# A change to a kernel

A Trainium2 kernel in raw Bass for eight cores. Each change is traced through the code before it is run; then its result is given, and at the end why.

## The inputs

From the reference program:

~~~python
D_MODEL = 1024
BATCH = 2
SEQ = 8192
DEPTH = 1
MEM_LEN = 256
EPS = 1e-6
LRU_WIDTH = 512
LRU_BLOCKS = 8
LRU_BLOCK = LRU_WIDTH // LRU_BLOCKS
CONV_WIDTH = 4
LRU_C = 8.0
MLA_HEADS = 8
QK_NOPE = 64
QK_ROPE = 32
QK_HEAD = QK_NOPE + QK_ROPE
V_DIM = 64
Q_LORA = 256
KV_LORA = 128
MLA_WIDTH = MLA_HEADS * V_DIM
ROPE_THETA = 10000.0
Q_BLOCK = 128
MIX_WIDTH = LRU_WIDTH + MLA_WIDTH
OFF_Y = LRU_WIDTH
OFF_CQ = 2 * LRU_WIDTH
OFF_CKV = OFF_CQ + Q_LORA
OFF_KR = OFF_CKV + KV_LORA
IN_COLS = OFF_KR + QK_ROPE
MEM_HEADS = 4
MEM_HEAD_DIM = 128
MEM_WIDTH = MEM_HEADS * MEM_HEAD_DIM
D_FF = 2816
FFN_CONV = 3
def setup_inputs(seed: int = 0) -> dict:
    key = jax.random.key(seed)
    ks = iter(jax.random.split(key, 40))
    f32 = jnp.float32
    def w(shape, fan_in):
        return jax.random.normal(next(ks), (DEPTH,) + shape, f32) * (fan_in ** -0.5)
    def gain(shape):
        return 1.0 + 0.05 * jax.random.normal(next(ks), (DEPTH,) + shape, f32)
    def bias(shape):
        return 0.01 * jax.random.normal(next(ks), (DEPTH,) + shape, f32)
    x = jax.random.normal(next(ks), (BATCH, SEQ, D_MODEL), f32)
    mem = jax.random.normal(next(ks), (BATCH, MEM_LEN, D_MODEL), f32)
    positions = jnp.broadcast_to(jnp.arange(SEQ, dtype=jnp.int32)[None, :], (BATCH, SEQ))
    u = jax.random.uniform(next(ks), (DEPTH, 2, LRU_WIDTH), f32, 0.9, 0.999)
    s = u ** (1.0 / LRU_C)
    lru_lambda = jnp.log(s) - jnp.log1p(-s)
    return {
        "x": x,
        "mem": mem,
        "positions": positions,
        "attn_norm": gain((D_MODEL,)),
        "w_in": w((D_MODEL, IN_COLS), D_MODEL),
        "lru_conv_w": w((2, CONV_WIDTH, LRU_WIDTH), CONV_WIDTH),
        "lru_conv_b": bias((2, LRU_WIDTH)),
        "lru_w_a": w((2, LRU_BLOCKS, LRU_BLOCK, LRU_BLOCK), LRU_BLOCK),
        "lru_b_a": bias((2, LRU_WIDTH)),
        "lru_w_i": w((2, LRU_BLOCKS, LRU_BLOCK, LRU_BLOCK), LRU_BLOCK),
        "lru_b_i": bias((2, LRU_WIDTH)),
        "lru_lambda": lru_lambda,
        "q_a_norm": gain((Q_LORA,)),
        "w_uq": w((Q_LORA, MLA_HEADS * QK_HEAD), Q_LORA),
        "kv_a_norm": gain((KV_LORA,)),
        "w_ukv": w((KV_LORA, MLA_HEADS * (QK_NOPE + V_DIM)), KV_LORA),
        "mla_q_norm": gain((QK_HEAD,)),
        "mla_k_norm": gain((QK_HEAD,)),
        "lru_out_norm": gain((LRU_WIDTH,)),
        "mla_out_norm": gain((MLA_WIDTH,)),
        "w_out": w((MIX_WIDTH, D_MODEL), MIX_WIDTH),
        "mem_attn_norm": gain((D_MODEL,)),
        "mem_norm": gain((D_MODEL,)),
        "w_mem_q": w((D_MODEL, MEM_WIDTH), D_MODEL),
        "w_mem_kv": w((D_MODEL, 2 * MEM_WIDTH), D_MODEL),
        "mem_q_norm": gain((MEM_HEAD_DIM,)),
        "mem_k_norm": gain((MEM_HEAD_DIM,)),
        "w_mem_o": w((MEM_WIDTH, D_MODEL), MEM_WIDTH),
        "ffn_norm": gain((D_MODEL,)),
        "w_up": w((D_MODEL, 2 * D_FF), D_MODEL),
        "ffn_conv_w": w((FFN_CONV, 2 * D_FF), FFN_CONV),
        "ffn_conv_b": bias((2 * D_FF,)),
        "w_down": w((D_FF, D_MODEL), D_FF),
    }
~~~

## The kernel

This version passes the check below. Parts that the changes do not touch are left out, as marked.

~~~python
import numpy as np
from contextlib import ExitStack
import concourse.bass as bass
import concourse.mybir as mybir
from concourse.bass_utils import run_bass_kernel_spmd
F32 = mybir.dt.float32
BF16 = mybir.dt.bfloat16
I32 = mybir.dt.int32
AF = mybir.ActivationFunctionType
ALU = mybir.AluOpType
EPS = 1e-6
D = 1024
DFF = 2816
MEM = 256
class Signal:
    def __init__(self, st, nc, name, known, seen):
        self.s = st.enter_context(nc.semaphore("s_" + name))
        self.n = 0
        self.known = known.get(name, {})
        self.seen = seen.setdefault(name, {})
    def tick(self, *name):
        self.n += 1
        self.seen[name] = self.n
        return 1
    def tick16(self, *name):
        self.n += 16
        self.seen[name] = self.n
        return 16
    def at(self, *name):
        return self.known[name] if self.known else 1
def ffn_windows(CH):
    nw = -(-CH // 510)
    if CH % 512 == 0 and CH >= 512:
        nw = max(nw, 1)
    base = CH // nw
    rem = CH - base * nw
    sizes = [base + (1 if i < rem else 0) for i in range(nw)]
    starts = [sum(sizes[:i]) for i in range(nw)]
    return list(zip(starts, sizes))
# ... lines 40 to 42 left out
    def add(name, n):
        nonlocal c
        o[name] = (c, n)
        c += n
# ... lines 47 to 71 left out
PPL = pp_layout()
def build(CH):
    known = {}
    _write(CH, {}, known)
    return _write(CH, known, {})
def _write(CH, known, seen):
    NB = CH // 512
    NKEY = 4 * CH
    NKT = NKEY // 128
    NKB = NKEY // 512
    NOWN = CH + 2
    NTL = CH // 128
    WINS = ffn_windows(CH)
    nc = bass.Bass("TRN2", target_bir_lowering=False)
    def din(name, shape, dt=F32):
        return nc.dram_tensor(name, list(shape), dt, kind="ExternalInput").ap()
# ... lines 88 to 106 left out
    out_d = nc.dram_tensor("out", [CH, D], F32, kind="ExternalOutput").ap()
    with ExitStack() as st:
        ASZ = 53200
        arena = st.enter_context(nc.sbuf_tensor("arena", [128, ASZ], F32))
        psum = st.enter_context(nc.psum_tensor("psum", [128, 8 * 512], F32))
        ps = [psum[:, 512 * i:512 * (i + 1)] for i in range(8)]
        def sig(name):
            return Signal(st, nc, name, known, seen)
        regs = [[0, ASZ]]
        def words(n):
            for r in regs:
                if r[1] - r[0] >= n:
                    r[0] += n
                    return r[0] - n
            raise AssertionError(("no room in SBUF", n, regs))
        def f32(n):
            o = words(n)
            return arena[:, o:o + n]
        def bf(n):
            m = (n + 1) // 2
            o = words(m)
            return arena[:, o:o + m].bitcast(BF16)[:, 0:n]
        PP = f32(PPL["_n"])
        def ppc(name, i=0, rows=slice(0, 128)):
            o = PPL[name][0]
            return PP[rows, o + i:o + i + 1]
        CONST = f32(8)
# ... lines 134 to 136 left out
        GKS = CONST[:, 3:4]
        GQS = CONST[:, 4:5]
        NEGH = f32(8)
        POSH = f32(8)
        IDF = f32(128)
        IDENT = bf(128)
        ONESB = bf(128)
        ONESF = f32(128)
        LP = f32(192)
        lam_o, flg_o, ba_o, bi_o = (PPL[n][0] for n in ("lam", "flg", "ba", "bi"))
        fwo, fbo = PPL["fw"][0], PPL["fb"][0]
        CAR = f32(64)
        nt_o = regs[0][0]
        GBC = f32(D)
        NT_X = [f32(D) for _ in range(2)]
        NT_J = bf(D)
        NT_H = [bf(D) for _ in range(2)]
        NT_S = [f32(2) for _ in range(2)]
        POSB = [f32(512) for _ in range(2)]
# ... lines 156 to 159 left out
        RST = [f32(512) for _ in range(2)]
        CKSQ = bf(1024)
        LO3 = [x.rearrange("p k t -> p (k t)").bitcast(F32).rearrange("p (c t) -> p c t", c=4) for x in X3]
        U = RST
        regs[:] = [[nt_end, ASZ]]
        ckvn_o = regs[0][0]
        CKVN = bf(NKEY)
        KT = [bf(NKEY)]
# ... lines 168 to 172 left out
        QSTASH = KT[0].bitcast(F32)
# ... lines 174 to 179 left out
        LRB = f32(-(-(CH + 1) // -(-(CH + 1) // 512)))
# ... lines 181 to 184 left out
        xro_o = regs[0][0]
# ... lines 186 to 189 left out
        RSO = f32(NOWN)
        KRB = f32(512)
        ck_o = regs[0][0]
        CK = [f32(512) for _ in range(2)]
        LOSQ3 = arena[:, ck_o:ck_o + 1024].bitcast(BF16).rearrange("p (c t) -> p c t", c=4)
        XH3 = bf(8 * 2).rearrange("p (k t) -> p k t", k=8)
        XHSQ3 = bf(8 * 2).rearrange("p (k t) -> p k t", k=8)
        HE3 = f32(8).rearrange("p (c t) -> p c t", c=4)
        HESQ3 = bf(8).rearrange("p (c t) -> p c t", c=4)
        xr_o = regs[0][0]
        XR3 = [f32(4 * 515).rearrange("p (c t) -> p c t", c=4) for _ in range(2)]
        regs[0][0] = xr_o
        HF3 = bf(4 * (CH + 1)).rearrange("p (c t) -> p c t", c=4)
        STGX3 = arena[:, xro_o:xro_o + 8 * 672].rearrange("p (k c) -> p k c", k=8)
        STGY3 = arena[:, lru_o:lru_o + 8 * 768].rearrange("p (k c) -> p k c", k=8)
        regs[:] = [[keep_end, ASZ]]
        KM3 = bf(4 * MEM).rearrange("p (h t) -> p h t", h=4)
        VM3 = bf(2 * 512).rearrange("p (t c) -> p t c", t=2)
        hole_o = regs[0][0]
        oc_o = regs[0][0]
        OC = f32(1024)
        RK = [f32(NKT) for _ in range(2)]
        PHS, PH, OCH, OCR, GQK = f32(2 * NKT), bf(2 * NKT), f32(2), f32(2), f32(1)
        SQH = bf(2)
        SST, RTOK = f32(NTL + 1), f32(NTL + 1)
        wq_o = pass1_end
# ... lines 216 to 218 left out
        WUKV = bf(1024)
# ... lines 220 to 222 left out
        TAB = f32(NOWN)
# ... lines 224 to 226 left out
        KSQ = bf(NKEY)
# ... lines 228 to 230 left out
        QT = []
# ... lines 232 to 236 left out
        PT = [NT_X[i // 2].bitcast(BF16)[:, 1024 * (i % 2):1024 * (i % 2 + 1)] for i in range(4)]
        RB = GBC
        QAF, QE1, QE2 = (b.bitcast(F32) for b in (NT_J, NT_H[0], NT_H[1]))
        QRB = POSB[0]
        QDG = POSB[1]
        RQ = f32(4)
        SQQ = bf(512)
        SQO = bf(1024)
        WMQ3 = bf(8 * 512).rearrange("p (k c) -> p k c", k=8)
        DQM = [bf(512) for _ in range(2)]
# ... lines 247 to 251 left out
        MEMX = [f32(D) for _ in range(2)]
        regs[:] = [[xro_o, vv0_o]]
        GBM = f32(D)
# ... lines 255 to 259 left out
        XT = [arena[:, o:o + D] for o in xr_at]
# ... lines 261 to 271 left out
        DRB = [f32(512) for _ in range(2)]
        DRD = [f32(512) for _ in range(2)]
# ... lines 274 to 278 left out
        DSQ = [SQO[:, 512 * i:512 * i + 512] for i in range(2)]
# ... lines 280 to 283 left out
        ROUNDS = [4, 4, 4, 4, 4, 2]
        GP = 4
        NR = len(ROUNDS)
# ... lines 287 to 294 left out
        ECG = [NT_X[0][:, 0:512], NT_X[0][:, 512:1024], GBC[:, 0:512]]
        ECU = [NT_X[1][:, 0:512], NT_X[1][:, 512:1024], GBC[:, 512:1024]]
# ... lines 297 to 299 left out
        pos_in = [sig("pos_in%d" % i) for i in range(1)]
        p_mm, p_out, p_act, stash, q_tab = (sig(n) for n in ("p_mm", "p_out", "p_act", "stash", "q_tab"))
        wg_in = [sig("wg_in%d" % i) for i in range(2)]
        consts, ident, lp_act, lp = (sig(n) for n in ("consts", "ident", "lp_act", "lp"))
        n_sum, n_var, n_rstd, n_hb, n_tr, n_ht = (sig(n) for n in ("n_sum", "n_var", "n_rstd", "n_hb", "n_tr", "n_ht"))
        mk_mm, mk_sq, mk_ss, mk_rb, mk_done, mv_mm, mv_done = (sig(n) for n in ("mk_mm", "mk_sq", "mk_ss", "mk_rb", "mk_done", "mv_mm", "mv_done"))
        wx_in, wy_in, xh_in, wx_pad, wx, wy = (sig(n) for n in ("wx_in", "wy_in", "xh_in", "wx_pad", "wx", "wy"))
        wx2 = sig("wx2")
        xt_ld = [sig("xt_ld%d" % i) for i in range(2)]
        xsq, pj_mm, pj_out, nrm_mm, nrm_ln, nrm_rb, kvsq, krt, krsq, ckvn, cqn = (
            sig(n) for n in ("xsq", "pj_mm", "pj_out", "nrm_mm", "nrm_ln", "nrm_rb", "kvsq", "krt", "krsq", "ckvn", "cqn"))
        rope, sine, rtab, kr_e, car, halo = (sig(n) for n in ("rope", "sine", "rtab", "kr_e", "car", "halo"))
        conv, xcb, g_mm, g_t, g_e, g_s, g_i, g_b, scan, hf_out, lo_w, lo_sq, mixl, gelu, tap0 = (
            sig(n) for n in ("conv", "xcb", "g_mm", "g_t", "g_e", "g_s", "g_i", "g_b", "scan", "hf_out", "lo_w", "lo_sq", "mixl", "gelu", "tap0"))
        b_init, wqa, kt_rope = (sig(n) for n in ("b_init", "wqa", "kt_rope"))
        qk, ex, pv, acc_out, o_rec, o_mul, side = (sig(n) for n in ("qk", "ex", "pv", "acc_out", "o_rec", "o_mul", "side"))
        bk_mm, bk_sq, bk_ss, rk, bv_mm, bq_mm, bq_w, bq_ss, bq_rb, bq_pow, bq_bc, hs_mm, hs_ex, ho_mm, ho_w = (
            sig(n) for n in ("bk_mm", "bk_sq", "bk_ss", "rk", "bv_mm", "bq_mm", "bq_w", "bq_ss", "bq_rb", "bq_pow", "bq_bc", "hs_mm", "hs_ex", "ho_mm", "ho_w"))
        on_sq, on_ss, on_g, rtok, rsum, tailr = (sig(n) for n in ("on_sq", "on_ss", "on_g", "rtok", "rsum", "tailr"))
        wol_in, wom_in, cl_mm, cm_mm, cm_add = (sig(n) for n in ("wol_in", "wom_in", "cl_mm", "cm_mm", "cm_add"))
        xt_in = [sig("xt_in%d" % i) for i in range(4)]
        gb2_in, gb3_in, wmq_in, wmo_in = (sig(n) for n in ("gb2_in", "gb3_in", "wmq_in", "wmo_in"))
        dq_mm, dq_sq, dq_ss, dq_rb, dq, ds_mm, ds_ex, do_mm, dd_mm, d_rec, d_om, dm_mm, d_add, hnt = (
            sig(n) for n in ("dq_mm", "dq_sq", "dq_ss", "dq_rb", "dq", "ds_mm", "ds_ex", "do_mm", "dd_mm", "d_rec", "d_om", "dm_mm", "d_add", "hnt"))
        r1, r2, h1, h2, t1_mm, t1_out, t3_mm, t3_out, t3h_out = (
            sig(n) for n in ("r1", "r2", "h1", "h2", "t1_mm", "t1_out", "t3_mm", "t3_out", "t3h_out"))
# ... lines 326 to 330 left out
        KB = K1 + NB + 1
        NS = 3 * NB
        nwo = -(-(CH + 1) // 512)
        wsz = [(CH + 1) // nwo + (1 if i < (CH + 1) % nwo else 0) for i in range(nwo)]
        wins = [("slot", w // NB, w % NB, 512) for w in range(NS)]
        wins += [("fwd", 3, sum(wsz[:i]), wsz[i]) for i in range(nwo)]
        wins += [("bwd", 4, CH - sum(wsz[:i + 1]), wsz[i]) for i in range(nwo)]
        NL = len(wins)
        W0 = [0, NB, 2 * NB, NS, NS + nwo, NL]
        def blk(k):
            if k < K1:
                return "p", k // NB, k % NB * 512, 512
            if k < KB - 1:
                return "y", 3, (NB - 1 - (k - K1)) * 512, 512
            return "h", 3, CH, 2
        def units(k):
            return [("x", 0), ("x", 1), ("x", 2), ("x", 3), ("kv", 0), ("kr", 0)] if k < K1 else [
                ("y", 0), ("y", 1), ("y", 2), ("y", 3), ("cq", 0), ("cq", 1)]
        def x_of(k):
            return XH3 if k == KB - 1 else X3[k % 2]
        def tap_src(w, ct, tp):
            kind, _, t0, n = wins[w]
            if kind == "slot":
                return XR3[w % 2][:, ct, tp:tp + n]
            o = t0 + tp if kind == "fwd" else t0 + 6 - tp
            return XRO3[:, ct, o:o + n]
        def rstd_of(k):
            kind, s, t0, n = blk(k)
            return RST[k % 2][:, 0:n] if kind == "p" and s < 3 else RSO[:, t0:t0 + n]
        def norms(i):
            if 0 <= i + 1 < K1:
                yield "kv", i + 1
            elif K1 <= i + 1 < KB:
                yield "cq", i + 1
            if 0 <= i + 3 < K1 or i + 3 == KB - 1:
                yield "ss", i + 3
            if 0 <= i - 1 < NL and wins[i - 1][0] == "bwd":
                yield "lo", i - 1
            if i == NL + 1:
                yield "lo", NL
        A_ITERS = range(-5, NL + 3)
# ... lines 372 to 379 left out
        NP = CH // 1024
        NT_ALL = 8 * NP * NKT
# ... lines 382 to 410 left out
        def halo_steps(h):
            for j in range(hparts(h)):
                yield ("hq", h, j)
            yield None
            yield ("hs", h)
            yield None
            yield ("hx", h)
            yield None
            for j in range(hparts(h)):
                yield ("hp", h, j)
            yield None
            yield ("ho", h)
        def hparts(h):
            return 8 if h else 4
# ... lines 425 to 447 left out
        def attention_steps():
            for h in range(8):
# ... lines 450 to 452 left out
                for p in range(NP):
                    for t in range(NKT):
                        i = (h * NP + p) * NKT + t
                        Q = i // NKT
# ... lines 457 to 476 left out
        def last_side():
            order = [(NTL, 0), (NTL, 1)] + [(ti, half) for ti in range(NTL) for half in range(2)]
            room = 2 * NKT * NP // 2
            steps = [None] * (NP * NKT)
            first = NKT // 4
            for n, (ti, half) in enumerate(order):
                steps[first + n * (NP * NKT - first - 2) // len(order)] = ("cl", 7, ti, half)
            return steps
# ... lines 485 to 508 left out
        NU = 4 + NTL
        def unit(u):
            return (None, u, 2) if u < 4 else ((u - 4) // 4, u % 4, 512)
        def tile(ti):
            return (CH, 2, None) if ti == NTL else (ti * 128, 128, ti // 4)
# ... lines 514 to 546 left out
        def side_ready(pe, step):
            if side_before[step]:
                pe.wait_ge(side.s, side.at(*side_before[step]))
            else:
                pe.wait_ge(p_out.s, p_out.at("qn", nqb - 1))
        c_tiles = [(i * 128, 128) for i in range(NTL)] + [(CH, 2)]
        HS = 8 * NP * NKT - NP * NKT
        NW = len(WINS)
        E_ALL = 22 * NW
        def e_last(r):
            return (R0[r] + ROUNDS[r]) * NW - 1
        def e_steps():
            for r in range(NR + 1):
                downs = [("dn", r - 1, ti, half) for ti in range(NTL) for half in range(2)] if r else []
                ups = ROUNDS[r] * NW if r < NR else 0
                done = 0
                for k in range(ups):
                    yield ("up", r, k // NW, k % NW, R0[r] * NW + k)
                    while done < len(downs) and done < max(0, k - 1) * len(downs) // (ups - 2):
                        yield downs[done]
                        done += 1
                yield from downs[done:]
        def end_of_stage(e, no):
            e.drain().then_inc(stage_end.s, 1)
            e.wait_ge(stage_end.s, 5 * no)
        def tr_bank(i):
            return ps[6 + i % 2]
        def norm_sum(act, i, x, n):
            if i:
                act.wait_ge(n_sum.s, n_sum.at(i - 1))
            act.activation(out=NT_J[0:n], in_=x, func=AF.Square, accum_out=NT_S[i % 2][0:n, 0:1]).then_inc(n_sum.s, n_sum.tick(i))
        def norm_var(dve, i, n):
            dve.wait_ge(n_sum.s, n_sum.at(i))
            dve.tensor_scalar(out=NT_S[i % 2][0:n, 1:2], in0=NT_S[i % 2][0:n, 0:1], scalar1=1.0 / D, scalar2=EPS, op0=ALU.mult,
                              op1=ALU.add).then_inc(n_var.s, n_var.tick(i))
        def norm_scale(dve, i, x, n, gb):
            rs = NT_S[i % 2][0:n, 1:2]
            dve.wait_ge(n_rstd.s, n_rstd.at(i))
            if i >= 2:
                dve.wait_ge(n_tr.s, n_tr.at(i - 2))
            dve.scalar_tensor_tensor(out=NT_H[i % 2][0:n], in0=x, scalar=rs, in1=gb[0:n], op0=ALU.mult,
                                     op1=ALU.mult).then_inc(n_hb.s, n_hb.tick(i))
        def norm_rstd(pool, i, n):
            rs = NT_S[i % 2][0:n, 1:2]
            pool.wait_ge(n_var.s, n_var.at(i))
            pool.tensor_tensor(out=rs, in0=rs, in1=NEGH[0:n, 0:1], op=ALU.pow).then_inc(n_rstd.s, n_rstd.tick(i))
        def norm_transpose(pe, i, n):
            pbf = tr_bank(i).bitcast(BF16)
            pe.wait_ge(n_hb.s, n_hb.at(i))
            for kc in range(8):
                ins = pe.transpose(pbf[:, kc * 128:kc * 128 + n], NT_H[i % 2][0:n, kc * 128:(kc + 1) * 128], IDENT[0:n, 0:n])
            ins.then_inc(n_tr.s, n_tr.tick(i))
        def tr_src(i, n):
            return tr_bank(i).bitcast(BF16).rearrange("p (k t) -> p k t", k=8)[:, :, 0:n]
        def sp_program(sp):
            sp.dma_start(out=PP, in_=pp_d).then_inc(pp_in.s, pp_in.tick16("pp"))
            sp.dma_start(out=STGX3[:, :, 0:512], in_=w_in[:, 0:512].rearrange("(k p) c -> p k c", p=128)).then_inc(wx_in.s, wx_in.tick16(0))
            sp.dma_start(out=STGX3[:, :, 512:672], in_=w_in[:, 1280:1440].rearrange("(k p) c -> p k c", p=128)).then_inc(wx_in.s, wx_in.tick16(1))
            sp.dma_start(out=STGY3, in_=w_in[:, 512:1280].rearrange("(k p) c -> p k c", p=128)).then_inc(wy_in.s, wy_in.tick16("w"))
            for s in range(4):
                if s >= 1:
                    sp.wait_ge(rope.s, rope.at("cast", s - 1))
                sp.dma_start(out=RP0.bitcast(I32), in_=posk[s]).then_inc(pos_in[0].s, pos_in[0].tick16("k", s))
            sp.wait_ge(pj_mm.s, pj_mm.at(KB - 1, 5))
            sp.wait_ge(g_mm.s, g_mm.at(W0[4] - 1, 3, 1))
            for mt in range(2):
                sp.dma_start(out=MEMX[mt], in_=mem_d[mt * 128:(mt + 1) * 128, :]).then_inc(x_in[mt].s, x_in[mt].tick16(mt))
            sp.wait_ge(conv.s, conv.at(NL - 1, 3, 0))
            sp.dma_start(out=GBM, in_=gvec[2, :].partition_broadcast(128)).then_inc(gbc_in.s, gbc_in.tick16("mem"))
            end_of_stage(sp, 1)
# ... lines 617 to 633 left out
        def pool_program(pool):
# ... lines 635 to 640 left out
            pool.memset(ONESB, 1.0)
            pool.memset(ONESF, 1.0).then_inc(consts.s, consts.tick("all"))
            pool_stage_a(pool)
            end_of_stage(pool, 1)
# ... lines 645 to 673 left out
        def up_weights(pool, j):
            for s in range(2):
                pool.dma_start(out=WUP4[j % 3][:, :, s, :], in_=w_up[:, s * DFF + j * 128:s * DFF + (j + 1) * 128].rearrange(
                    "(k p) c -> p k c", p=128)).then_inc(wu_in[j % 3].s, wu_in[j % 3].tick16(j, s))
        def pool_stage_a(pool):
            def gates_in(k):
                if k >= 2:
                    pool.wait_ge(g_mm.s, g_mm.at(W0[k - 1] - 1, 3, 1))
                pool.dma_start(out=WGL4[k % 2][:, :, 0, :], in_=wa_d[k].rearrange("c i o -> i c o")).then_inc(
                    wg_in[k % 2].s, wg_in[k % 2].tick16(k, 0))
                pool.dma_start(out=WGL4[k % 2][:, :, 1, :], in_=wi_d[k].rearrange("c i o -> i c o")).then_inc(
                    wg_in[k % 2].s, wg_in[k % 2].tick16(k, 1))
            pool.memset(WX3[:, :, 640:704], 0.0).then_inc(wx_pad.s, wx_pad.tick("zero"))
            pool.memset(CAR, 0.0).then_inc(consts.s, consts.tick("A"))
            for i in A_ITERS:
                w = i + 1
                if 0 <= w < NL:
                    n = wins[w][3]
                    kind, kw, t0, _ = wins[w]
                    if w == 0:
                        pool.wait_ge(wy.s, wy.at("all"))
                    if kind == "slot":
                        pool.wait_ge(pj_out.s, pj_out.at(w, 3))
                    elif kind == "fwd":
                        pool.wait_ge(pj_out.s, pj_out.at(NS + min(NB - 1, (t0 + n - 1) // 512), 3))
                        if t0 == 0:
                            pool.wait_ge(halo.s, halo.at(NS))
                    cwo = PPL["cw"][0] + kw * 16
                    for ct in range(4):
                        if i >= 0:
                            pool.wait_ge(g_i.s, g_i.at(i, ct))
                        pool.tensor_scalar(out=XC3[:, ct, 0:n], in0=tap_src(w, ct, 3), scalar1=PP[:, cwo + ct * 4 + 3:cwo + ct * 4 + 4],
                                           scalar2=ppc("cb", 4 * kw + ct), op0=ALU.mult, op1=ALU.add).then_inc(tap0.s, tap0.tick(w, ct))
                    for ct in range(4):
                        if w >= 1:
                            pool.wait_ge(g_mm.s, g_mm.at(w - 1, ct, 1))
                        pool.wait_ge(conv.s, conv.at(w, ct, 0))
                        pool.tensor_copy(out=XCB3[:, ct, 0:n], in_=XC3[:, ct, 0:n]).then_inc(xcb.s, xcb.tick(w, ct))
                k = i + 4
                if 0 <= k < KB - 1:
                    _, s, t0, n = blk(k)
                    if k >= 2:
                        pool.wait_ge(pj_mm.s, pj_mm.at(k - 2, 5))
                    pool.dma_start(out=X3[k % 2], in_=xt[s, :, t0:t0 + n].rearrange("(k p) t -> p k t", p=128)).then_inc(
                        xt_ld[k % 2].s, xt_ld[k % 2].tick16(k))
                if i == -4:
                    for s in range(2):
                        gates_in(s)
                    pool.dma_start(out=XH3, in_=xht.rearrange("(k p) t -> p k t", p=128)).then_inc(xh_in.s, xh_in.tick16("x"))
                for s in range(2, 5):
                    if i == W0[s - 1] + 1:
                        gates_in(s)
                j = i - (K1 - NB - 2)
                if 0 <= j < NB:
                    pool.wait_ge(q_tab.s, q_tab.at("c"))
                    pool.wait_ge(xcb.s, xcb.at(w, 3))
                    for o, y in ((60, RP1), (62, RP2)):
                        if j == 0:
# ... lines 732 to 736 left out
                if i == KB - 2:
                    pool.wait_ge(pj_mm.s, pj_mm.at(KB - 1, 5))
                    for c2 in range(2):
                        pool.dma_start(out=WQA4[:, c2, :, 0:96], in_=w_uq[c2 * 128:(c2 + 1) * 128, :].rearrange("p (h c) -> p h c", h=8)).then_inc(
                            wuq_in.s, wuq_in.tick16(c2))
                    pool.dma_start(out=WUKV, in_=w_ukv).then_inc(wukv_in.s, wukv_in.tick16("w"))
                if i == NL - 1:
                    pool.wait_ge(conv.s, conv.at(NL - 1, 3, 0))
                    pool.dma_start(out=WMKV3, in_=w_mkv.rearrange("(k p) c -> p k c", p=128)).then_inc(wmkv_in.s, wmkv_in.tick16("w"))
                    pool.wait_ge(xcb.s, xcb.at(NL - 1, 3))
                    for row, o, e in ((96, 0, 60), (64, CH, 62)):
                        pool.tensor_copy(out=TAB[row:row + 32, 0:CH], in_=QSTASH[32:64, o:o + CH])
                        pool.tensor_copy(out=TAB[row:row + 32, CH:CH + 2], in_=CAR[32:64, e:e + 2]).then_inc(stash.s, stash.tick("tab", row))
                        pool.wait_ge(stash.s, stash.at("tab", row))
                if 0 <= i < NL and wins[i][0] == "fwd":
                    _, _, t0, n = wins[i]
                    pool.wait_ge(scan.s, scan.at(i, 3))
                    pool.tensor_copy(out=HF3[:, :, t0:t0 + n], in_=TI3[:, :, 0:n]).then_inc(hf_out.s, hf_out.tick(i))
        def own_part(w):
            t0 = wins[w][2]
            return (1, 0) if t0 < 0 else (0, t0)
        def pe_program(pe):
            pe_stage_a(pe)
            end_of_stage(pe, 1)
            pe_head0(pe)
            pe_stage_b(pe)
            pe_stage_d(pe)
            end_of_stage(pe, 2)
            pe_stage_e(pe)
        def pe_stage_a(pe):
            def proj(k, us):
                n = blk(k)[3]
                w3 = WX3 if k < K1 else WY3
                for u in us:
                    g = 6 * k + u
                    if g >= 2:
                        pe.wait_ge(pj_out.s, pj_out.at((g - 2) // 6, (g - 2) % 6))
                    for kc in range(8):
                        ins = pe.matmul(ps[g % 2][:, 0:n], lhsT=w3[:, kc, u * 128:(u + 1) * 128], rhs=x_of(k)[:, kc, :],
                                        start=(kc == 0), stop=(kc == 7))
                    ins.then_inc(pj_mm.s, pj_mm.tick(k, u))
            def gates(w, cts):
                _, k, _, n = wins[w]
                if w == W0[k] and cts[0] == 0:
                    pe.wait_ge(wg_in[k % 2].s, wg_in[k % 2].at(k, 1))
                for ct in cts:
                    if ct >= 2:
                        pe.wait_ge(g_t.s, g_t.at(w, ct - 2, 1))
                    elif w >= 1:
                        pe.wait_ge(g_t.s, g_t.at(w - 1, ct + 2, 1))
                    pe.wait_ge(xcb.s, xcb.at(w, ct))
                    for gate in range(2):
                        pe.matmul(ps[4 + 2 * (ct % 2) + gate][:, 0:n], lhsT=WGL4[k % 2][:, ct, gate, :], rhs=XCB3[:, ct, 0:n],
                                  start=True, stop=True).then_inc(g_mm.s, g_mm.tick(w, ct, gate))
            for i in A_ITERS:
                if 0 <= i < NL:
                    gates(i, (2, 3))
                if 0 <= i + 2 < KB:
                    proj(i + 2, range(2, 6))
                for u in norms(i):
                    what, k = u
                    b = nrm_no[u]
                    if b >= 2:
                        pe.wait_ge(nrm_ln.s, nrm_ln.at(*nrm_key[b - 2]))
                    bank = ps[2 + b % 2]
                    if what == "kv":
                        pe.wait_ge(kvsq.s, kvsq.at(k))
                        ins = pe.matmul(bank, lhsT=ONESB[:, 0:128], rhs=CKSQ[:, 0:512], start=True, stop=True)
                    elif what == "cq":
                        n = blk(k)[3]
                        pe.wait_ge(kvsq.s, kvsq.at(k, 1))
                        for c2 in range(2):
# ... lines 809 to 815 left out
                    else:
                        pe.wait_ge(lo_sq.s, lo_sq.at(k))
                        lo, n, sq = (0, 2, HESQ3) if k == NL else (own_part(k)[0], wins[k][3], LOSQ3)
                        for ct in range(4):
                            ins = pe.matmul(bank[:, lo:n], lhsT=ONESB[:, 0:128], rhs=sq[:, ct, lo:n], start=(ct == 0), stop=(ct == 3))
                    ins.then_inc(nrm_mm.s, nrm_mm.tick(*u))
                if 0 <= i + 3 < KB:
                    if i + 3 == 0:
                        pe.wait_ge(wx.s, wx.at("all"))
                        pe.wait_ge(wx2.s, wx2.at("all"))
                    if i + 3 == K1:
                        pe.wait_ge(wy.s, wy.at("all"))
                    if i + 3 < KB - 1:
                        pe.wait_ge(xt_ld[(i + 3) % 2].s, xt_ld[(i + 3) % 2].at(i + 3))
# ... lines 830 to 832 left out
        def pe_head0(pe):
            def bank_free(step):
                before = pre_before[step]
                if before:
                    what, n = before
                    done = p_act if what == "v" else p_out
                    pe.wait_ge(done.s, done.at("qb" if what == "q" else what, n))
            pe.wait_ge(ident.s, ident.at("id"))
            pe.wait_ge(wukv_in.s, wukv_in.at("w"))
            for step in pre_list:
# ... lines 843 to 914 left out
        def pe_stage_b(pe):
            for step in attention_steps():
# ... lines 917 to 991 left out
                elif what == "hq":
# ... lines 993 to 997 left out
                    HB = NKT // hparts(h)
# ... lines 999 to 1003 left out
                elif what == "hp":
# ... lines 1005 to 1007 left out
                    HB = NKT // hparts(h)
# ... lines 1009 to 1157 left out
        def dn_no(r, ti, half):
            return (r * NTL + ti) * 2 + half
        def dn_key(gd):
            return gd // (2 * NTL), (gd // 2) % NTL, gd % 2
# ... lines 1162 to 1174 left out
        def rstd_from(act, out, sums, dim, eps, done, key):
            act.activation(out=out, in_=sums, func=AF.Ln, scale=1.0 / dim, bias=eps).then_inc(done.s, done.tick(*key, "ln"))
            act.wait_ge(done.s, done.at(*key, "ln"))
            act.activation(out=out, in_=out, func=AF.Exp, scale=-0.5).then_inc(done.s, done.tick(*key))
        def lcol(o, k, ct):
            return LP[:, o + 4 * k + ct:o + 4 * k + ct + 1]
        def act_stage_a(act):
            def gate_branch(k, cts):
                if K1 <= k < KB:
                    _, _, t0, n = blk(k)
                    for ct in cts:
                        act.wait_ge(pj_out.s, pj_out.at(k, ct))
                        act.activation(out=GG3[:, ct, t0:t0 + n], in_=U[ct % 2][:, 0:n], func=AF.Gelu_apprx_tanh).then_inc(gelu.s, gelu.tick(k, ct))
# ... lines 1188 to 1380 left out
            def row_root(src, rows, rs, done, ti):
                act.activation(out=NT_J[0:rows], in_=src, func=AF.Square, accum_out=rs[0:rows, 0:1]).then_inc(done.s, done.tick(ti, "sum"))
                act.wait_ge(done.s, done.at(ti, "sum"))
                act.activation(out=rs[0:rows, 1:2], in_=rs[0:rows, 0:1], func=AF.Ln, scale=1.0 / D, bias=CONST[0:rows, 0:1]).then_inc(
                    done.s, done.tick(ti, "ln"))
                act.wait_ge(done.s, done.at(ti, "ln"))
                act.activation(out=rs[0:rows, 1:2], in_=rs[0:rows, 1:2], func=AF.Exp, scale=-0.5).then_inc(done.s, done.tick(ti))
            def token_root(what, rows, cols):
                act.activation(out=RTOK[rows, cols], in_=SST[rows, cols], func=AF.Ln, scale=1.0 / 512, bias=CONST[rows, 0:1]).then_inc(
                    rtok.s, rtok.tick(what, "ln"))
                act.wait_ge(rtok.s, rtok.at(what, "ln"))
                act.activation(out=RTOK[rows, cols], in_=RTOK[rows, cols], func=AF.Exp, scale=-0.5).then_inc(rtok.s, rtok.tick(what))
# ... lines 1393 to 1466 left out
        def act_stage_e(act):
            def silu(it):
                act.wait_ge(up_c.s, up_c.at(2 * it, 2))
                c_ = ECG[it % 3]
                n = WINS[it % NW][1]
                act.activation(out=c_[:, 0:n], in_=c_[:, 0:n], func=AF.Silu).then_inc(up_sg.s, up_sg.tick(it))
            for step in e_steps():
# ... lines 1474 to 1477 left out
                for s, c_ in enumerate((ECG[it % 3], ECU[it % 3])):
# ... lines 1479 to 1482 left out
                    act.activation(out=c_[:, 0:n], in_=ps[(2 * it + s) % 5][:, 1:n + 1], func=AF.Identity, scale=PP[:, fwo + 3 * chn + 1:fwo + 3 * chn + 2],
                                   bias=PP[:, fbo + chn:fbo + chn + 1]).then_inc(up_c0.s, up_c0.tick(it, s))
                if it:
                    silu(it - 1)
            silu(E_ALL - 1)
        def dve_program(dve):
            dve.wait_ge(consts.s, consts.at("all"))
            dve.wait_ge(pp_in.s, pp_in.at("pp"))
            dve.tensor_scalar(out=IDENT, in0=IDF, scalar1=0.0, scalar2=None, op0=ALU.is_equal).then_inc(ident.s, ident.tick("id"))
            dve.wait_ge(ident.s, ident.at("id"))
            dve.tensor_scalar(out=IDF, in0=IDF, scalar1=0.0, scalar2=None, op0=ALU.is_equal).then_inc(ident.s, ident.tick("f32"))
            dve.wait_ge(lp_act.s, lp_act.at("ln"))
            dve.tensor_scalar(out=LP[:, 20:40], in0=LP[:, 0:20], scalar1=-4.0, scalar2=None, op0=ALU.mult).then_inc(lp.s, lp.tick("half"))
# ... lines 1496 to 1498 left out
            dve.tensor_scalar(out=LP[:, 60:80], in0=PP[:, ba_o:ba_o + 20], scalar1=0.5, scalar2=None, op0=ALU.mult)
            dve.tensor_scalar(out=LP[:, 80:100], in0=PP[:, bi_o:bi_o + 20], scalar1=0.5, scalar2=None, op0=ALU.mult).then_inc(lp.s, lp.tick("all"))
            dve_stage_a(dve)
            end_of_stage(dve, 1)
# ... lines 1503 to 1507 left out
        def dve_stage_a(dve):
            def fl(k, i):
                return PP[:, flg_o + 4 * k + i:flg_o + 4 * k + i + 1]
            def nfl(k, i):
                return LP[:, 40 + 4 * k + i:40 + 4 * k + i + 1]
            def step(ins, *key):
                ins.then_inc(car.s, car.tick(*key))
                dve.wait_ge(car.s, car.at(*key))
            def keep(k, what, lo, hi, last):
                for o, u in ((lo, 2), (hi, 3)):
                    w = 4 if what == "state" else 12
                    c = CAR[:, o:o + w] if what == "state" else CAR[:, o:o + w].rearrange("p (c t) -> p c t", c=4)
                    step(dve.tensor_scalar(out=c, in0=c, scalar1=nfl(k, u), scalar2=None, op0=ALU.mult), k, what, "k", u)
                    step(dve.scalar_tensor_tensor(out=c, in0=last, scalar=fl(k, u), in1=c, op0=ALU.mult, op1=ALU.add), k, what, "u", u)
            def pick(k, what, lo, hi, to):
                w = 4 if what == "state" else 12
                step(dve.tensor_scalar(out=CAR[:, to:to + w], in0=CAR[:, lo:lo + w], scalar1=fl(k, 0), scalar2=None, op0=ALU.mult), k, what, "p")
                step(dve.scalar_tensor_tensor(out=CAR[:, to:to + w], in0=CAR[:, hi:hi + w], scalar=fl(k, 1), in1=CAR[:, to:to + w], op0=ALU.mult,
                                              op1=ALU.add), k, what, "q")
# ... lines 1527 to 1538 left out
            for kc in range(4):
                for to, of, n in ((0, 0, 640), (704, 640, 32), (736, 656, 16), (752, 640, 16)):
                    ins = dve.tensor_scalar(out=WX3[:, kc, to:to + n], in0=STGX3[:, kc, of:of + n], scalar1=ppc("gat", kc), scalar2=None, op0=ALU.mult)
            ins.then_inc(wx.s, wx.tick("all"))
            def evac(k, u):
                kind, s, t0, n = blk(k)
# ... lines 1545 to 1547 left out
                if what == "x":
                    out = XR3[k % 2][:, c, 3:515] if s < 3 else XRO3[:, c, 3 + t0:3 + t0 + n]
                    dve.tensor_tensor(out=out, in0=pb, in1=rstd_of(k), op=ALU.mult).then_inc(pj_out.s, pj_out.tick(k, u))
                elif what == "kv":
                    dve.tensor_tensor(out=CK[k % 2], in0=pb, in1=rstd_of(k), op=ALU.mult).then_inc(pj_out.s, pj_out.tick(k, u))
                elif what == "kr":
                    r, j = slice(64, 128), t0 // 512
                    key0 = s * CH + t0
                    if k >= 1:
                        dve.wait_ge(krsq.s, krsq.at(k - 1))
                    dve.tensor_tensor(out=T1[r], in0=pb[r, :], in1=rstd_of(k)[r], op=ALU.mult).then_inc(pj_out.s, pj_out.tick(k, u))
                    dve.wait_ge(pj_out.s, pj_out.at(k, u))
                    dve.tensor_copy(out=TABK[64:96], in_=FC[32 * j:32 * j + 32, 0:512]).then_inc(krt.s, krt.tick(k))
                    dve.tensor_copy(out=TABK[96:128], in_=FS[32 * j:32 * j + 32, 0:512]).then_inc(rtab.s, rtab.tick(k, "tab"))
# ... lines 1562 to 1564 left out
                elif what == "y":
                    if c >= 2:
                        dve.wait_ge(gelu.s, gelu.at(k, c - 2))
                    elif k > K1:
                        dve.wait_ge(gelu.s, gelu.at(k - 1, c + 2))
                    dve.tensor_tensor(out=U[c % 2][:, 0:n], in0=pb[:, 0:n], in1=rstd_of(k), op=ALU.mult).then_inc(pj_out.s, pj_out.tick(k, u))
                else:
                    dve.tensor_tensor(out=CQ3[k % 2][:, c, 0:n], in0=pb[:, 0:n], in1=rstd_of(k), op=ALU.mult).then_inc(pj_out.s, pj_out.tick(k, u))
            def taps(w, ct):
                kind, kw, t0, n = wins[w]
                cwo = PPL["cw"][0] + (kw * 4 + ct) * 4
                out = XC3[:, ct, 0:n]
                for tp in (2, 1, 0):
                    cw = PP[:, cwo + tp:cwo + tp + 1]
                    if tp == 2:
                        dve.wait_ge(tap0.s, tap0.at(w, ct))
                    else:
                        dve.wait_ge(conv.s, conv.at(w, ct, tp + 1))
                    ins = dve.scalar_tensor_tensor(out=out, in0=tap_src(w, ct, tp), scalar=cw, in1=out, op0=ALU.mult, op1=ALU.add)
                    ins.then_inc(conv.s, conv.tick(w, ct, tp))
            for i in A_ITERS:
                w = i - 2
                if (0 <= w < NL and wins[w][0] == "bwd") or w == NL:
                    lo, t0 = own_part(w) if w < NL else (0, CH)
                    n = wins[w][3] if w < NL else 2
                    src = LO3[w % 2] if w < NL else HE3
                    dve.wait_ge(nrm_rb.s, nrm_rb.at("lo", w))
                    for ct in range(4):
                        dve.scalar_tensor_tensor(out=MIXL3[:, ct, t0:t0 + n - lo], in0=src[:, ct, lo:n], scalar=ppc("glru", ct), in1=LRB[:, lo:n],
                                                 op0=ALU.mult, op1=ALU.mult).then_inc(mixl.s, mixl.tick(w, ct))
                if w == NL:
                    break
# ... lines 1597 to 1618 left out
                if 0 <= k < K1:
                    _, s, t0, _ = blk(k)
                    if 2 <= k:
                        dve.wait_ge(conv.s, conv.at(k - 2, 3, 0))
                    if s < 3 and t0:
                        dve.wait_ge(pj_out.s, pj_out.at(k - 1, 3))
                        dve.tensor_copy(out=XR3[k % 2][:, :, 0:3], in_=XR3[(k - 1) % 2][:, :, 512:515]).then_inc(halo.s, halo.tick(k))
                    elif t0 == 0:
                        if s:
                            dve.wait_ge(pj_out.s, pj_out.at(k - 1, 3))
                            keep(s - 1, "halo", 8, 20, XR3[(k - 1) % 2][:, :, 512:515])
                        if s < 3:
# ... lines 1631 to 1646 left out
                if 0 <= i < NL:
                    n = wins[i][3]
                    for ct in range(4):
                        dve.wait_ge(g_t.s, g_t.at(i, ct, 1))
                        dve.scalar_tensor_tensor(out=TI3[:, ct, 0:n], in0=TI3[:, ct, 0:n], scalar=1.0, in1=XC3[:, ct, 0:n], op0=ALU.add,
                                                 op1=ALU.mult).then_inc(g_i.s, g_i.tick(i, ct))
                w = i + 1
                for ct in range(4):
                    if 0 <= k < KB:
                        evac(k, 2 + ct)
                    if 0 <= w < NL:
                        kind, _, t0, n = wins[w]
                        if ct == 0:
                            if kind == "slot":
                                dve.wait_ge(halo.s, halo.at(w))
                                dve.wait_ge(pj_out.s, pj_out.at(w, 3))
                            elif kind == "fwd":
                                dve.wait_ge(pj_out.s, pj_out.at(NS + min(NB - 1, (t0 + n - 1) // 512), 3))
                            if w == 0:
                                dve.wait_ge(wy.s, wy.at("all"))
                        if i >= 0:
                            dve.wait_ge(g_i.s, g_i.at(i, ct))
                        taps(w, ct)
                if late_rope is not None:
                    slot_angles(dve, late_rope)
                if 0 <= i < NL:
# ... lines 1673 to 1681 left out
                    for ct in range(4):
                        dve.wait_ge(g_i.s, g_i.at(i, ct))
                        dve.wait_ge(g_s.s, g_s.at(i, ct))
                        dve.tensor_tensor(out=TI3[:, ct, 0:n], in0=TI3[:, ct, 0:n], in1=A23[:, ct, 0:n], op=ALU.mult).then_inc(g_b.s, g_b.tick(i, ct))
                    for ct in range(4):
                        dve.wait_ge(g_b.s, g_b.at(i, ct))
# ... lines 1688 to 1721 left out
            dve.tensor_scalar(out=FC, in0=FS, scalar1=0.25, scalar2=None, op0=ALU.add).then_inc(rope.s, rope.tick("add", s))
# ... lines 1723 to 1791 left out
        def dve_stage_b(dve):
            r = slice(64, 96)
            for step in attention_steps():
                what, h = step[0], step[1]
                kt, qt = KT[h % 2], QT[h % 2]
                if what == "out":
                    Q = step[2]
# ... lines 1799 to 1806 left out
                elif what == "mul":
                    Q = step[2]
# ... lines 1809 to 1892 left out
                elif what == "sq":
                    Q = step[2]
# ... lines 1895 to 1897 left out
                elif what == "ssq":
                    Q = step[2]
# ... lines 1900 to 1916 left out
        def squares(dve, c, Q):
            on = ON3[:, c, Q % NP * 1024:Q % NP * 1024 + 1024]
            dve.wait_ge(o_mul.s, o_mul.at(Q))
            dve.tensor_tensor(out=SQO, in0=on, in1=on, op=ALU.mult).then_inc(on_sq.s, on_sq.tick(Q))
            dve.wait_ge(on_sq.s, on_sq.at(Q))
            dve.tensor_scalar(out=on, in0=on, scalar1=ppc("gmla", c), scalar2=None, op0=ALU.mult).then_inc(on_g.s, on_g.tick(Q))
        def token_sums(dve, c, Q, bank, done, key):
            p0 = Q % NP * 8
            dve.wait_ge(on_ss.s, on_ss.at(Q))
            if c == 0:
                dve.tensor_copy(out=SST[:, p0:p0 + 8], in_=bank[:, 0:8]).then_inc(done.s, done.tick(*key))
            else:
                dve.wait_ge(side.s, side.at("ssq", 2 * c - 1, Q - 2 * NP))
                dve.tensor_tensor(out=SST[:, p0:p0 + 8], in0=SST[:, p0:p0 + 8], in1=bank[:, 0:8], op=ALU.add).then_inc(done.s, done.tick(*key))
        def dve_stage_d(dve):
            lastQ = 8 * NP - 1
            def scaled(ti, rs, root, out, gb, ready):
                rows = tile(ti)[1]
                dve.wait_ge(root.s, root.at(ti))
                dve.scalar_tensor_tensor(out=out[0:rows], in0=XT[ti][0:rows], scalar=rs[0:rows, 1:2], in1=gb[0:rows], op0=ALU.mult,
                                         op1=ALU.mult).then_inc(ready.s, ready.tick(ti))
# ... lines 1938 to 2016 left out
            def gate(r, jj, w, it):
                t0, n = WINS[w]
                dve.wait_ge(up_sg.s, up_sg.at(it))
                dve.wait_ge(up_c.s, up_c.at(2 * it + 1, 2))
                if r >= 2 and w == 0 and jj == 0:
                    dve.wait_ge(dn_mm.s, dn_mm.at(r - 2, NTL - 1, 1))
                dve.tensor_tensor(out=ACTT3[r % 2][:, jj, t0:t0 + n], in0=ECG[it % 3][:, 0:n], in1=ECU[it % 3][:, 0:n], op=ALU.mult).then_inc(
                    up_act.s, up_act.tick(it))
# ... lines 2025 to 2055 left out
            def _(sp):
                sp_program(sp)
            @block.gpsimd
            def _(pool):
                pool_program(pool)
            @block.tensor
            def _(pe):
                pe_program(pe)
            @block.scalar
            def _(act):
                act_program(act)
            @block.vector
            def _(dve):
                dve_program(dve)
    return nc
def _cols(v, rows=128):
    v = np.asarray(v, np.float32)
    return np.ascontiguousarray(v.reshape(-1, rows).T)
def prep_core(inp, b, c, CH):
# ... lines 2075 to 2101 left out
    def put(name, arr):
        o, n = PPL[name]
        arr = np.asarray(arr, f32)
        if arr.ndim == 1:
            arr = np.broadcast_to(arr[None, :], (128, arr.shape[0]))
        assert arr.shape[1] == n, (name, arr.shape, n)
        pp[:arr.shape[0], o:o + n] = arr
    put("flg", flg.reshape(-1))
    put("msk", msk)
    cw = np.zeros((128, 5, 4, 4), f32)
# ... lines 2112 to 2124 left out
        for ct in range(4):
# ... lines 2126 to 2133 left out
    def rotperm(g):
        g = np.asarray(g, f32)
        r = g.copy()
        r[64:80] = g[80:96]
        r[80:96] = g[64:80]
        return r
# ... lines 2140 to 2145 left out
    put("gqc", np.tile(gq[64:96], 4)[:, None]); put("gqs", np.tile(rotperm(gq)[64:96], 4)[:, None])
    put("gat", _cols(inp["attn_norm"][0]))
    put("gkc", np.tile(gk[64:96], 4)[:, None]); put("gks", np.tile(rotperm(gk)[64:96], 4)[:, None])
# ... lines 2149 to 2173 left out
_NC_CACHE = {}
def kernel(**inputs):
    inputs = {k: np.asarray(v) for k, v in inputs.items()}
    B, SEQ, _ = inputs["x"].shape
    CH = SEQ // 4
# ... lines 2179 to 2189 left out
~~~

## The check

Each version is built for the chip and then run in the instruction-level simulator with its race detector on. The run must end, and the outputs must be finite and agree with the reference within bounds. A version can fail by a data race, a semaphore race, a deadlock, NaN or inf, wrong values, a read of memory that it has not written, or a refusal by the build. The simulator fills memory that was never written with NaN and refuses most reads of bytes that still belong to an earlier tile.

## Change 1, to the kernel above

~~~diff
--- before.py
+++ after.py
@@ -200,6 +200,7 @@
         XR3 = [f32(4 * 515).rearrange("p (c t) -> p c t", c=4) for _ in range(2)]
         regs[0][0] = xr_o
         HF3 = bf(4 * (CH + 1)).rearrange("p (c t) -> p c t", c=4)
+        DG = arena[:, xro_o:xro_o + 3 * 12 * 128].rearrange("p (k c t o) -> p k c t o", k=3, c=4, t=3)
         STGX3 = arena[:, xro_o:xro_o + 8 * 672].rearrange("p (k c) -> p k c", k=8)
         STGY3 = arena[:, lru_o:lru_o + 8 * 768].rearrange("p (k c) -> p k c", k=8)
         regs[:] = [[keep_end, ASZ]]
@@ -309,8 +310,8 @@
         xsq, pj_mm, pj_out, nrm_mm, nrm_ln, nrm_rb, kvsq, krt, krsq, ckvn, cqn = (
             sig(n) for n in ("xsq", "pj_mm", "pj_out", "nrm_mm", "nrm_ln", "nrm_rb", "kvsq", "krt", "krsq", "ckvn", "cqn"))
         rope, sine, rtab, kr_e, car, halo = (sig(n) for n in ("rope", "sine", "rtab", "kr_e", "car", "halo"))
-        conv, xcb, g_mm, g_t, g_e, g_s, g_i, g_b, scan, hf_out, lo_w, lo_sq, mixl, gelu, tap0 = (
-            sig(n) for n in ("conv", "xcb", "g_mm", "g_t", "g_e", "g_s", "g_i", "g_b", "scan", "hf_out", "lo_w", "lo_sq", "mixl", "gelu", "tap0"))
+        conv, xcb, g_mm, g_t, g_e, g_s, g_i, g_b, scan, hf_out, lo_w, lo_sq, mixl, gelu, tap0, dg, cv_mm = (
+            sig(n) for n in ("conv", "xcb", "g_mm", "g_t", "g_e", "g_s", "g_i", "g_b", "scan", "hf_out", "lo_w", "lo_sq", "mixl", "gelu", "tap0", "dg", "cv_mm"))
         b_init, wqa, kt_rope = (sig(n) for n in ("b_init", "wqa", "kt_rope"))
         qk, ex, pv, acc_out, o_rec, o_mul, side = (sig(n) for n in ("qk", "ex", "pv", "acc_out", "o_rec", "o_mul", "side"))
         bk_mm, bk_sq, bk_ss, rk, bv_mm, bq_mm, bq_w, bq_ss, bq_rb, bq_pow, bq_bc, hs_mm, hs_ex, ho_mm, ho_w = (
@@ -346,6 +347,8 @@
         def units(k):
             return [("x", 0), ("x", 1), ("x", 2), ("x", 3), ("kv", 0), ("kr", 0)] if k < K1 else [
                 ("y", 0), ("y", 1), ("y", 2), ("y", 3), ("cq", 0), ("cq", 1)]
+        def on_pe(w):
+            return 0 <= w < NS - 1
         def x_of(k):
             return XH3 if k == KB - 1 else X3[k % 2]
         def tap_src(w, ct, tp):
@@ -709,6 +712,16 @@
                             pool.wait_ge(g_mm.s, g_mm.at(w - 1, ct, 1))
                         pool.wait_ge(conv.s, conv.at(w, ct, 0))
                         pool.tensor_copy(out=XCB3[:, ct, 0:n], in_=XC3[:, ct, 0:n]).then_inc(xcb.s, xcb.tick(w, ct))
+                if i in (-3, 1, 5):
+                    s = (i + 3) // 4
+                    pool.wait_ge(ident.s, ident.at("f32"))
+                    pool.wait_ge(wx.s, wx.at("all"))
+                    pool.wait_ge(wx2.s, wx2.at("all"))
+                    for ct in range(4):
+                        for tp in range(3):
+                            cwo = PPL["cw"][0] + (s * 4 + ct) * 4 + tp
+                            ins = pool.tensor_scalar(out=DG[:, s, ct, tp, :], in0=IDF, scalar1=PP[:, cwo:cwo + 1], scalar2=None, op0=ALU.mult)
+                    ins.then_inc(dg.s, dg.tick(s))
                 k = i + 4
                 if 0 <= k < KB - 1:
                     _, s, t0, n = blk(k)
@@ -780,6 +793,8 @@
                 if w == W0[k] and cts[0] == 0:
                     pe.wait_ge(wg_in[k % 2].s, wg_in[k % 2].at(k, 1))
                 for ct in cts:
+                    if ct < 2 and on_pe(w):
+                        pe.wait_ge(conv.s, conv.at(w, 2 * ct + 1, 0))
                     if ct >= 2:
                         pe.wait_ge(g_t.s, g_t.at(w, ct - 2, 1))
                     elif w >= 1:
@@ -788,11 +803,25 @@
                     for gate in range(2):
                         pe.matmul(ps[4 + 2 * (ct % 2) + gate][:, 0:n], lhsT=WGL4[k % 2][:, ct, gate, :], rhs=XCB3[:, ct, 0:n],
                                   start=True, stop=True).then_inc(g_mm.s, g_mm.tick(w, ct, gate))
+            def convolve(w):
+                kw = wins[w][1]
+                if w == W0[kw]:
+                    pe.wait_ge(dg.s, dg.at(kw))
+                pe.wait_ge(halo.s, halo.at(w))
+                pe.wait_ge(pj_out.s, pj_out.at(w, 3))
+                for ct in range(4):
+                    if w >= 1:
+                        pe.wait_ge(g_t.s, g_t.at(w - 1, 2 + ct // 2, 1))
+                    for tp in range(3):
+                        ins = pe.matmul(ps[4 + ct], lhsT=DG[:, kw, ct, tp, :], rhs=tap_src(w, ct, tp), start=(tp == 0), stop=(tp == 2))
+                    ins.then_inc(cv_mm.s, cv_mm.tick(w, ct))
             for i in A_ITERS:
                 if 0 <= i < NL:
                     gates(i, (2, 3))
                 if 0 <= i + 2 < KB:
                     proj(i + 2, range(2, 6))
+                if on_pe(i + 1):
+                    convolve(i + 1)
                 for u in norms(i):
                     what, k = u
                     b = nrm_no[u]
@@ -1574,6 +1603,11 @@
                 kind, kw, t0, n = wins[w]
                 cwo = PPL["cw"][0] + (kw * 4 + ct) * 4
                 out = XC3[:, ct, 0:n]
+                if on_pe(w):
+                    dve.wait_ge(tap0.s, tap0.at(w, ct))
+                    dve.wait_ge(cv_mm.s, cv_mm.at(w, ct))
+                    dve.tensor_tensor(out=out, in0=out, in1=ps[4 + ct], op=ALU.add).then_inc(conv.s, conv.tick(w, ct, 0))
+                    return
                 for tp in (2, 1, 0):
                     cw = PP[:, cwo + tp:cwo + tp + 1]
                     if tp == 2:
~~~

### Trace

1. Hunks in order.
 - DG: a new f32 view of 3*12*128 = 4608 words at `xro_o`, the address of STGX3 and, from the names, of XRO3.
 - Signals `dg` and `cv_mm` are added.
 - `on_pe(w)` is true for w = 0..NS-2.
 - Pool builds diagonals at i = -3, 1, 5.
 - `gates` gains a wait on `conv`.
 - `convolve` writes ps[4..7] from DG and XR3, and is called between `proj(i + 2, ...)` and the norms.
 - `taps` becomes one add from PSUM for those windows.

2. Numbers. CH = 2048, NB = 4, NS = 12, so `on_pe` covers w = 0..10. nwo = 5 and NL = 22. K1's line is left out; `blk` with `k // NB` reaching 3 makes it 16, so KB = 21. The rearrange gives o = 4608/36 = 128, and each `DG[:, s, ct, tp, :]` is a contiguous [128, 128].

3. Values. DG[p, o] = IDF[p, o] * cw[p]. IDF is 1 on the diagonal after the second `is_equal`, which ticks `ident` "f32". The matmul sums DG[p, m] * x[p, t], leaving cw[m] * x[m, t]. The column `(s * 4 + ct) * 4 + tp` matches `(kw * 4 + ct) * 4` plus tp in `taps`. Tap 3 and the bias stay on Pool in `tap0`. The three taps accumulate with start on tp 0 and stop on tp 2, and DVE adds the sum once. The value is the old one in another order.

4. Legality. lhsT and rhs are both f32, 128 rows by 128 and by 512 columns; the output is 512 f32, one bank. DVE's `in0` is SBUF and `in1` is PSUM, a single PSUM input. Pool touches only SBUF: DG, IDF, PP. XR3 rows are 515 wide, and tp = 2 reaches column 513. The matmul reads all 128 XR3 partitions and a zero in DG does not excuse an unwritten word, so every XR3 partition must be written. Columns 0..2 come under `halo.at(w)` and 3..514 under `pj_out.at(w, 3)`; PE waits on both. PP is ordered behind `ident`, since DVE waits `pp_in` before producing it.

5. Does DG overwrite STGX3 while it is still being scaled? Pool waits `wx` "all" (DVE, kc 0..3) and `wx2` "all". The producer of `wx2` is left out. PE demands the same pair at i = -3 before the first projection, so the pair is meant to cover all of WX3. That orders the overwrite after the staging reads.

6. Could Pool's early wait hang? At i = -3 Pool has already issued X block 0, gates 0 and 1, and XH3 (all at i = -4); block 1's load follows the dg block. The DVE `wx` code stands ahead of DVE's loop. SP's weight loads have no waits before them. PE too needs both signals at its i = -3. Only an unseen `wx2` producer that first needs block 1 would close a cycle, and no printed line does that. At i = 1 and 5 the waits are already met. (i+3)//4 gives s = 0, 1, 2, needed at PE iterations -1, 3, 7, each later than its build.

7. Does one increment on the last of twelve Pool instructions cover the rest? The Trainium skill's GPSIMD page says that a core takes the next instruction when it finishes its own share, and that completion needs all eight cores. When the twelfth completes, each core has therefore finished the preceding eleven. `dg` covers all.

8. When does XRO3 take these bytes? Evacuation of block 12 has s = 3 and writes XRO3. Its units 0 and 1 are projected at PE iteration 9 in the `i + 3` section, after `convolve(10)` in the same iteration. The projecting call itself is in the left-out lines at 830-832, but it belongs under that printed `if`. DVE's evacuation reads the bank under `pj_mm`, and the Trainium skill's TensorE page says matmuls start and complete in program order. So `pj_mm.at(12, 0)` puts window 10's DG reads behind it. The halo part for k = 12 first waits `conv.at(10, 3, 0)`, itself behind `cv_mm` of (10, 3). Window 11 would be convolved at i = 10, beside those writes, and `on_pe` excludes it.

9. Bank handover into `convolve`. Take w = 5: the last users are gates(4, 2) in banks 4 and 5, and gates(4, 3) in 6 and 7. ct = 0, 1 wait g_t(4, 2, 1); ct = 2, 3 wait g_t(4, 3, 1), the second gate's tick in each pair. Projections use banks 0 and 1, norms 2 and 3. w = 0 has no earlier gate user.

10. Bank handover out. gates(5, 0) writes banks 4 and 5, read by the adds of ct 0 and 1; it waits conv(5, 1, 0). gates(5, 1) writes 6 and 7 and waits conv(5, 3, 0). The Trainium skill warns that two engines on one bank and quadrant collide even at different bytes, so the whole pair must be drained; index 2*ct+1 is the later add of each pair. gates(5, 2) and (5, 3) follow through g_t(5, 0, 1) and g_t(5, 1, 1).

11. Does the moved `g_t` wait make a cycle, standing now before the norms? At PE i = 4, `proj(6, 2..5)` comes first, and unit 4 waits pj_out(6, 2). DVE evacuates that after its loop over g_t(4, ct, 1) for all ct. PE already depended on those ticks before reaching `convolve(5)`, so nothing new is demanded of ACT. For gates(5, 1), conv(5, 3, 0) needs evac(6, 2..5), whose projections precede `convolve`, plus tap0(5, 3) from Pool, which needs g_i(4, 3). None of these needs PE's later work.

12. XR3 reuse. Block 7 overwrites XR3[1] after conv(5, 3, 0), which follows PE's four cv_mm ticks and Pool's tap0. HF3 overlays XR3 only from forward windows, later still. In `taps` the intermediate conv ticks vanish; the printed waits name only tp = 0 outside `taps`. XC3's in-place add is ordered after Pool by tap0, and Pool's copy after it by conv(w, ct, 0).

13. Signals. `dg` is raised by Pool alone, `cv_mm` by PE alone, `conv` still by DVE alone; no count can be met by a different producer. Two more semaphores on under 200 visible ones have to fit the 256 on the core, of which some are reserved. The loop variables `s`, `cwo`, `ct` in Pool are reassigned before their next use, and `w` is untouched.

14. Weighing. The riskiest access is DG over XRO3, closed by excluding window 11 and by `pj_mm` order after `convolve(10)`. The bank reuse is closed by the two conv waits. What remains is the unseen `wx2` producer. The forecast is that this version will pass.

Verdict before the run: it passes the check (chance of passing: 83 in 100).

### Result

The version deadlocked.

~~~text
DeadlockException: Deadlock detected!
simulate(): machine quiescent with 5 timeline(s) still parked — deadlock:
  Core 0: PE waits for DVE, DVE waits for PE.
  Core 0: PE is stuck at I-1009 (EventSemaphore, just before kernel.py:788): s_pj_out (Sem144) is 9 and must be >= 10. DVE I-22852 (TensorTensor, kernel.py:1579) would add 1, but comes 3 instructions after I-22849, where DVE is stuck; 116 more instructions would add to it.
  Core 0: DVE is stuck at I-22849 (EventSemaphore, just before kernel.py:1609): s_cv_mm (Sem175) is 0 and must be >= 1. PE I-1023 (Matmult, kernel.py:816) would add 1, but comes 14 instructions after I-1009, where PE is stuck; 43 more instructions would add to it.
  Core 0: ACT is stuck at I-16667 (EventSemaphore, just before kernel.py:1305): s_nrm_mm (Sem145) is 2 and must be >= 3. PE I-1035 (Matmult, kernel.py:833) would add 1, but comes 26 instructions after I-1009, where PE is stuck; 41 more instructions would add to it.
  Core 0: PL is stuck at I-178 (EventSemaphore, just before kernel.py:714): s_conv (Sem159) is 0 and must be >= 1. DVE I-22850 (TensorTensor, kernel.py:1609) would add 1, but comes 1 instruction after I-22849, where DVE is stuck; 175 more instructions would add to it.
  Core 0: SP is stuck at I-53 (EventSemaphore, just before kernel.py:612): s_rope (Sem153) is 9 and must be >= 10. DVE I-23007 (TensorCopy, kernel.py:1752) would add 1, but comes 158 instructions after I-22849, where DVE is stuck; 26 more instructions would add to it.
~~~

## Trying a fix

PE waits in `proj` for `s_pj_out` 10 and sees 9; DVE waits in `taps` for `s_cv_mm` 1 and sees 0. With six units a block, count 10 is pj_out(1, 3), which unit 5 of block 1 needs before reusing its bank. This is PE iteration -1. DVE interleaves evac(1, 2), taps(0, 0), evac(1, 3), and the new `dve.wait_ge(cv_mm.s, ...)` stands before that evacuation. PE raises cv_mm(0, 0) only in `convolve(0)`, placed after all of `proj(1, range(2, 6))`. ACT, Pool and SP wait behind the pair. With these banks and DVE's order kept, the convolution's ct 0 matmuls, which raise cv_mm(0, 0), must be issued before unit 5 of block 1, whose bank DVE frees between taps. Moving `convolve` ahead of `proj` supplies this for every window and keeps DVE's order; `gates(i, (2, 3))` must stay first, because `convolve` reuses their banks.

~~~diff
--- before.py
+++ after.py
@@ -819,8 +819,8 @@
                 if 0 <= i < NL:
                     gates(i, (2, 3))
+                if on_pe(i + 1):
+                    convolve(i + 1)
                 if 0 <= i + 2 < KB:
                     proj(i + 2, range(2, 6))
-                if on_pe(i + 1):
-                    convolve(i + 1)
                 for u in norms(i):
                     what, k = u
~~~

Window i + 1 needs only its own block's `pj_out` and `halo`, both from DVE's preceding iteration, and the gate ticks of window i, whose matmuls PE has issued. DVE already needs those ticks before evacuating unit 2, so the new order should close no cycle unless a left-out ACT wait needs projection 2 or 3. Banks, DG and XR3 keep their guards. The remaining risk is a race or an overlap of DG that the deadlock hid. Chance of passing: 82 in 100.

The patched version passed the check.

The run confirms that issuing `convolve(i + 1)` before `proj(i + 2, range(2, 6))` cures the cycle; the patched version was not run on a chip. Units 2 and 3 now also stand behind `convolve`'s `g_t` waits; from window 1 on, units 4 and 5 already did, through DVE's evacuations. The forecast's "needs only" is false, since first windows also wait `dg.at(kw)`. That `pj_out` and `halo` come from DVE's preceding iteration rests on a left-out line for `k`.

## Why change 1 failed

The rule comes from the code: each engine's program meets these waits in order, and neither can be met first. A chip would hang as well: the Trainium skill's page on hangs names an unsatisfiable set of semaphore waits as a usual cause. In the kernel before the change `taps` waited only for Pool and for DVE's own ticks, so `taps` put no evacuation behind an increment that PE issues only after its `proj(i + 2, range(2, 6))` of the same iteration.

The trace in hindsight. Step 11 went wrong. It asked about the moved `g_t` wait and closed with "None of these needs PE's later work." It looked at unit 4, which waits for pj_out(6, 2), and stopped there; unit 5 waits for pj_out(6, 3).

It also treated evac(6, 2..5) as free to run because their "projections precede `convolve`", without checking what the change had put between those evacuations. Reading `evac(k, 2 + ct)` and `taps(w, ct)` beside `pj_out.at((g - 2) // 6, (g - 2) % 6)` for one trip at `i = -1` shows the cycle. Step 14 inherits the miss where it says "What remains is the unseen `wx2` producer."

The message's totals fit step 2: 1 + 43 `cv_mm` ticks are 11 windows of four, and 9 + 1 + 116 `pj_out` ticks are 21 blocks of six. The DG overlay, bank handovers and XR3 reuse of steps 5, 8 to 10 and 12 hold in the patched version, which passed with them unchanged.

To carry over. When work moves to another engine and a new wait lands inside a loop that also frees that engine's PSUM banks or other buffers, step both engines' programs unit by unit, including the last unit of the batch, and check that the awaited increment does not stand behind a wait that needs a later part of that loop.
